# A change to a kernel

A Trainium2 kernel in Tile. Each change is traced through the code before it is run; then its result is given, and at the end why.

## The inputs

From the reference program:

~~~python
D_MODEL = 1024
BATCH = 1
SEQ = 256
DEPTH = 2
N_META = 16
BLOCK = 128
PAD = BLOCK - N_META
MLA_HEADS = 8
MLA_NOPE = 64
MLA_ROPE = 32
MLA_QK = MLA_NOPE + MLA_ROPE
MLA_V = 64
Q_LORA = 384
KV_LORA = 256
ROPE_BASE = 10000.0
FOX_HEADS = 8
FOX_DIM = 64
CONV_WIDTH = 3
D_FF = 4 * D_MODEL
EPS = 1e-6
NEG = -1e30
N_EVEN = (DEPTH + 1) // 2
N_ODD = DEPTH // 2
ATTN_SPLITS = (Q_LORA, KV_LORA, MLA_ROPE, FOX_HEADS * FOX_DIM, FOX_HEADS * FOX_DIM, FOX_HEADS * FOX_DIM, FOX_HEADS)
ATTN_IN = Q_LORA + KV_LORA + MLA_ROPE + 3 * FOX_HEADS * FOX_DIM + FOX_HEADS
MIX_OUT = MLA_HEADS * MLA_V + FOX_HEADS * FOX_DIM
N_MIXERS = 2
N_ATTN_LAYERS = (DEPTH + 1) // 2
N_MLSTM_LAYERS = DEPTH // 2
DA_HEADS = 8
DA_HEAD_DIM = 64
DA_V_DIM = 2 * DA_HEAD_DIM
DA_PROJ = 3 * DA_HEADS * 2 * DA_HEAD_DIM
Q_BLOCK = 128
REL_BUCKETS = 32
REL_MAX_DIST = 128
ML_HEADS = 4
ML_V_DIM = D_MODEL // ML_HEADS
ML_QK_DIM = ML_V_DIM // 2
ML_CHUNK = 64
CONV_WIDTH_2 = 4
D_FF_2 = 4 * D_MODEL
def setup_inputs(seed=0):
    out = dict(first_inputs(seed))
    for name, value in second_inputs(seed + 1).items():
        if name != "x":
            out[name + "_2"] = value
    return out
def setup_inputs(seed=0):
    import zlib
    import numpy as np
    out = dict(_drawn_inputs(seed))
    spreads = {}
    factors = {'g_mix': 3.331,
     'g_mlp': 3.057,
     'g_cq': 8.0,
     'g_ckv': 8.0,
     'g_q_mla': 8.0,
     'g_k_mla': 8.0,
     'g_q_fox': 8.0,
     'g_k_fox': 8.0,
     'b_forget': 64.0,
     'attn_lambda_q1_2': 200.0,
     'attn_lambda_k1_2': 3.395,
     'attn_lambda_q2_2': 23.208,
     'mlstm_norm_2': 13.216,
     'mlstm_b_i_2': 200.0,
     'mlstm_conv_b_2': 200.0,
     'mlstm_head_norm_2': 128.321,
     'rel_bias_2': 4.664,
     'attn_norm_2': 8.0,
     'attn_lambda_k2_2': 8.0,
     'attn_subln_2': 8.0,
     'mlp_norm_2': 8.0,
     'mlstm_conv_w_2': 4.613}
    for name, (base, spread) in spreads.items():
        noise = np.random.default_rng([zlib.crc32(name.encode()), seed]).standard_normal(out[name].shape)
        drawn = base * np.exp(spread * noise) if base else spread * noise
        out[name] = __import__('jax').numpy.asarray(drawn.astype(out[name].dtype))
    for name, factor in factors.items():
        out[name] = (out[name] * factor).astype(out[name].dtype)
    return out
~~~

## The kernel

This version passes the check below. Parts that the changes do not touch are left out, as marked.

~~~python
from contextlib import ExitStack
import concourse.bass as bass
import concourse.tile as tile
from concourse import mybir
F32 = mybir.dt.float32
F32R = mybir.dt.float32r
AF = mybir.ActivationFunctionType
ALU = mybir.AluOpType
AX = mybir.AxisListType
PSUM = bass.MemoryType.PSUM
DRAM = bass.MemoryType.DRAM
P = 128
D = 1024
NC8 = D // P
SEQ = 256
NMETA = 16
T = SEQ + NMETA
NM = 14
TM = T - NM
EPS = 1e-6
NEG = -1e30
LOW = -3.0e38
WBLK = 16
WG = 4
LAMBDA_INIT = 0.2
HOLD = 32
LAG = 4
HOLDN = 32
CUT_ATTN, CUT_DIFF = 4, 5
FOX_ORDER = (4, 5, 6, 7, 0, 1, 2, 3)
FOX_FIRST = 3
TOKCH = ((0, 16), (16, 128), (144, 128))
VEC_COLS = (
# ... lines 34 to 40 left out
VOFF = {}
# ... lines 42 to 45 left out
NVEC = _o
CST_COLS = (
# ... lines 48 to 50 left out
COFF = {}
# ... lines 52 to 55 left out
NCST = _o
BL = 384
X_HOME = 32
U_HOMES = (0, 8, 8, 0)
HOME = 8
BASE_TAGS = ("acc", "sq", "r_lg", "r_y", "r_t")
def queue_behind(tc, later, earlier):
    tc.add_manual_dep(
        later.ins, earlier.ins.name,
        mybir.DependencyInfo(mybir.DependencyClass.NoSync, mybir.DependencyReason.DATA),
        reason="issue order")
def starts_after(tc, later, earlier):
    tc.add_manual_dep(
        later.ins, earlier.ins.name,
        mybir.DependencyInfo(mybir.DependencyClass.Sync, mybir.DependencyReason.DATA),
        reason="both banks free")
class Weights:
    def __init__(self, tc, stream, rawp, wsp):
        self.tc, self.nc, self.stream, self.rawp, self.wsp = tc, tc.nc, stream, rawp, wsp
        self.held = (0, 0, None, None)
        self.pos = 0
        self.shared = False
        self.n = 0
    def _ensure(self):
        nc = self.nc
        if self.pos % WBLK == 0 and self.pos:
            self.raw = self.rawp.tile([P, WBLK * P], F32, name="raw")
            nc.sync.dma_start(self.raw, self.stream[self.pos // WBLK])
        if self.pos % WG == 0:
            o = (self.pos % WBLK) * P
            src = self.raw[:, o:o + WG * P]
            self.hi = self.wsp.tile([P, WG * P], F32R, name="whi")
            self.lo = self.wsp.tile([P, WG * P], F32R, name="wlo")
# ... lines 89 to 97 left out
    def hold(self, act, dve, skip):
        self.held = (self.pos + skip, self.pos + skip + HOLDN, act, dve)
    def first(self, i):
        if i == 0:
            self.raw = self.rawp.tile([P, WBLK * P], F32, name="raw")
        cs = slice(i * WG * P, (i + 1) * WG * P)
        self.nc.sync.dma_start(self.raw[:, cs], self.stream[0][:, cs])
    def one(self):
        self._ensure()
        o = (self.pos % WG) * P
        self.pos += 1
        return self.hi[:, o:o + P], self.lo[:, o:o + P]
    def wide(self):
        assert self.pos % WG == 0
        self._ensure()
        self.pos += WG
        return self.hi, self.lo
class Model:
    def __init__(self, ctx, tc, ins, out, tap=None):
        self.tc, self.nc, self.ins, self.out = tc, tc.nc, ins, out
        nc = self.nc
        self.v, self.s, self.g, self.te = nc.vector, nc.scalar, nc.gpsimd, nc.tensor
        self.tap = tap or (lambda name, ap: None)
        self.cp = ctx.enter_context(tc.tile_pool(name="cp", bufs=1))
        self.bp = ctx.enter_context(tc.tile_pool(name="bp", bufs=2))
        rawp = ctx.enter_context(tc.tile_pool(name="rawp", bufs=3))
        wsp = ctx.enter_context(tc.tile_pool(name="wsp", bufs=6))
        self.pd = ctx.enter_context(tc.tile_pool(name="pd", bufs=3, space=PSUM))
        self.ps = ctx.enter_context(tc.tile_pool(name="ps", bufs=2, space=PSUM))
        self.px = ctx.enter_context(tc.tile_pool(name="px", bufs=2, space=PSUM))
        self.py = ctx.enter_context(tc.tile_pool(name="py", bufs=1, space=PSUM))
        self.W = Weights(tc, ins["wstream"], rawp, wsp)
    def vec(self, name, i=0, p0=0, p1=P):
        o = VOFF[name] + i
        return self.vecs[p0:p1, o:o + 1]
    def cst(self, name, p0=0, p1=P):
        o = COFF[name]
        w = dict(CST_COLS)[name]
        return self.consts[p0:p1, o:o + w]
    def sel(self, rows, h):
        return self.cst("ident", 0, rows)[:, h:h + 1].to_broadcast([rows, P])
    def dtile(self, n, rows=P):
        t = self.pd.tile([P, 512], F32, name="d")
        return t[0:rows, 0:n]
    def xtile(self, n, rows=P):
        t = self.px.tile([P, 512], F32, name="x")
        return t[0:rows, 0:n]
    def stile(self):
        return self.ps.tile([P, 512], F32, name="s")
    def ytile(self, n, rows=P):
        t = self.py.tile([P, 512], F32, name="y")
        return t[0:rows, 0:n]
    def tmp(self, tag, n, rows=P, bufs=None, dt=F32, width=None):
        pool = self.bp if tag in BASE_TAGS else self.tp
        t = pool.tile([P, width or n], dt, tag=tag, name=tag, **({"bufs": bufs} if bufs else {}))
        return t[0:rows, 0:n]
    def mm3(self, pt, w, ah, al, first, last):
        wh, wl = w
        te = self.te
        te.matmul(pt, wh, ah, start=first, stop=False)
        te.matmul(pt, wh, al, start=False, stop=False)
        te.matmul(pt, wl, ah, start=False, stop=last)
    def bank(self, kinds, i, n):
        k = kinds[i] if i < len(kinds) else 'd'
        return {'d': self.dtile, 'x': self.xtile, 'y': self.ytile, 's': lambda n: self.stile()[:, 0:n]}[k](n)
    def group(self, ah, al, n, pt=None):
        if pt is None:
            pt = self.dtile(n)
        K = len(ah)
        for k in range(K):
            self.mm3(pt, self.W.one(), ah[k], al[k], k == 0, k == K - 1)
        return pt
    def split(self, out_h, out_l, src, scale=None):
        if scale is None:
            self.s.activation(out=out_h, in_=src, func=AF.Copy)
            self.v.tensor_tensor(out=out_l, in0=src, in1=out_h.bitcast(F32), op=ALU.subtract)
        else:
            self.s.activation(out=out_h, in_=src, func=AF.Copy, scale=scale)
            self.v.scalar_tensor_tensor(
                out=out_l, in0=src, scalar=scale, in1=out_h.bitcast(F32), op0=ALU.mult, op1=ALU.subtract)
    def rsqrt(self, out, src, scale=1.0, eps=(None, 0.0), mul=1.0, k=-40):
        rows, n = src.shape[0], src.shape[-1]
        lg = self.tmp("r_lg", n, rows, width=T)
        y = self.tmp("r_y", n, rows, width=T)
        t = self.tmp("r_t", n, rows, width=T)
        back = 2.0 ** (k // 2)
        kw = {} if eps[0] is None else {"bias": eps[0][0:rows]}
        self.s.activation(out=lg, in_=src, func=AF.Ln, scale=scale * 2.0 ** k, **kw)
        i1 = self.s.activation(out=y, in_=lg, func=AF.Exp, scale=-0.5)
        self.v.scalar_tensor_tensor(
            out=t, in0=y, scalar=-0.5 * mul * scale * 2.0 ** k * back, in1=y, op0=ALU.mult, op1=ALU.mult)
        self.v.scalar_tensor_tensor(out=t, in0=src, scalar=eps[1], in1=t, op0=ALU.add, op1=ALU.mult)
        i2 = self.v.scalar_tensor_tensor(out=out, in0=t, scalar=1.5 * mul * back, in1=y, op0=ALU.add, op1=ALU.mult)
        return i1, i2
    def eps_for(self, scale):
        return (self.eps, EPS / scale)
    def new_x(self, n, gain):
        self.xn = n
        self.acc = None
        o, pitch = (X_HOME, SEQ) if n == SEQ else (0, T)
        both = [self.xall[:, o + i * pitch:o + i * pitch + n] for i in range(2 * NC8)]
        self.xh, self.xl = both[:NC8], both[NC8:]
    def prep_first(self, c, h, gain, pst):
        n = self.xn
        self.split(self.xh[c], self.xl[c], h, self.vec(gain, c))
        sq = self.tmp("sq", n, width=T, bufs=4)
        if c % 3 == 1:
            self.s.activation(out=sq, in_=h, func=AF.Square)
        else:
            (self.g if c % 3 else self.v).tensor_tensor(out=sq, in0=h, in1=h, op=ALU.mult)
        self.te.matmul(pst, self.ones, sq, start=c == 0, stop=c == NC8 - 1)
# ... lines 209 to 225 left out
    def stats(self, pst=None):
        n = self.xn
        if pst is None:
            pst = self.xtile(n)
            self.v.tensor_tensor(out=self.acc, in0=self.sq7, in1=self.acc, op=ALU.add)
            self.te.matmul(pst, self.ones, self.acc, start=True, stop=True)
        rs = self.cp.tile([P, n], F32, tag="rs", name="rs", bufs=2, padded_shape=[P, T])
        i1, i2 = self.rsqrt(rs, pst, 1.0 / D, self.eps_for(1.0 / D))
        self.W.hold(i1, i2, HOLD)
        self.rs = rs
        return pst
    def tok_rs(self, chunks):
        rt = self.cp.tile([P, 4], F32, tag="rt", name="rt", bufs=2)
        row = self.dp.tile([1, T], F32, name="rs_row", bufs=2)
        end = chunks[-1][0] + chunks[-1][1]
        self.nc.sync.dma_start(row[:, 0:end], self.rs[0:1, 0:end])
        for i, (o, n) in enumerate(chunks):
            self.nc.sync.dma_start(rt[0:n, i:i + 1], row[0, o:o + n].unsqueeze(1))
        return rt
    def mlp(self, hv, n, after, home, extra=None):
        with self.tc.tile_pool(name="mlp", bufs=1) as mp, self.tc.tile_pool(name="mtp", bufs=2) as self.tp:
            self.mp = mp
            rs = self.rs
            K = 4 * NC8
            if home:
                mp.tile([P, home], F32, name="uhome")
            uh = [mp.tile([P, n], F32R, name=f"uh{m}") for m in range(K)]
            ul = [mp.tile([P, n], F32R, name=f"ul{m}") for m in range(K)]
# ... lines 254 to 266 left out
    def finish(self, ah, al, hv):
        te, v, s = self.te, self.v, self.s
        ident = self.cst("ident")
        K = len(ah)
        half = 4 * P
        fgain = self.mp.tile([P, D], F32, name="fgain")
        self.nc.sync.dma_start(fgain, self.ins["fgain"].partition_broadcast(P))
        ss = self.mp.tile([P, 2, 2], F32, name="ss")
        hg = [self.mp.tile([P, D], F32, name=f"hg{i}") for i in range(2)]
        sq = self.mp.tile([P, half], F32, name="hsq")
        part = self.mp.tile([P, 2, 2], F32, name="part")
        rt = self.mp.tile([P, 3, 2], F32, name="frt")
# ... lines 279 to 306 left out
            def passes(i, k):
                pt, ts = pts[i], slice(i * P, i * P + P)
                xh, xl = ah[k][:, ts], al[k][:, ts]
                wh, wl = ws[k]
                te.matmul(pt, xh, wh, start=k == 0, stop=False)
                te.matmul(pt, xh, wl, start=False, stop=False)
                te.matmul(pt, xl, wh, start=False, stop=k == K - 1)
                if k == 0:
                    for c in range(4):
                        te.matmul(pt[:, c * P:c * P + P], hv[4 * b + c][:, ts], ident, start=False, stop=False)
# ... lines 317 to 327 left out
    def project(self, ah, al, hv, n, after, cut=None, spare=False):
        for lo, hi in (((0, cut), (cut, len(ah))) if cut else ((0, len(ah)),)):
            last = hi == len(ah)
            for m in range(NC8):
                pt = self.stile()[:, 0:n] if spare and last and m in (3, 4) else None
                pt = self.group(ah[lo:hi], al[lo:hi], n, pt)
                self.v.tensor_tensor(out=hv[m], in0=pt, in1=hv[m], op=ALU.add)
                if last:
                    after(m)
    def norm_after(self, hv, n, gain, short=False):
        def after(m):
            if m == 0:
                self.new_x(n, gain)
            self.prep(m, hv[m], gain, short)
        return after
    def values(self, ah, al, chunks, evac):
        pts = [self.dtile(512, n) for _, n in chunks]
        K = len(ah)
        for k in range(K):
            wh, wl = self.W.wide()
            for (o, n), pt in zip(chunks, pts):
                xh, xl = ah[k][:, o:o + n], al[k][:, o:o + n]
                self.te.matmul(pt, xh, wh, start=k == 0, stop=False)
                self.te.matmul(pt, xh, wl, start=False, stop=False)
                self.te.matmul(pt, xl, wh, start=False, stop=k == K - 1)
        for i, pt in enumerate(pts):
            evac(i, pt)
    def attention(self, hv):
        with ExitStack() as c2:
            ap = c2.enter_context(self.tc.tile_pool(name="ap", bufs=1))
            self.tp = c2.enter_context(self.tc.tile_pool(name="atp", bufs=2))
# ... lines 359 to 362 left out
            v, s, g, te = self.v, self.s, self.g, self.te
            ident, ones = self.cst("ident"), self.ones
            oh = [ap.tile([P, TM], F32R, name=f"oh{c}") for c in range(8)]
            ol = [ap.tile([P, TM], F32R, name=f"ol{c}") for c in range(8)]
            def latent_proj(nch, cols, ahs, als, n):
                cs = []
                pts = [self.bank("dddss", c if cols == 0 else 2 + c, n) for c in range(nch)]
                K = len(ahs)
# ... lines 371 to 377 left out
                for pt in pts:
                    t = self.tmp("sq8", n, bufs=8, width=T)
                    v.tensor_tensor(out=t, in0=pt, in1=rs[:, cols:], op=ALU.mult)
                    cs.append(t)
                return cs
            def latent_norm(cs, gain, n):
                nch = len(cs)
                pst = self.xtile(n)
                for c in range(nch):
# ... lines 387 to 396 left out
                for c in range(nch):
                    t = cs[c]
                    v.scalar_tensor_tensor(out=t, in0=t, scalar=self.vec(gain, c), in1=b, op0=ALU.mult, op1=ALU.mult)
                    h_ = ap.tile([P, n], F32R, name=f"{gain}h{c}")
                    l_ = ap.tile([P, n], F32R, name=f"{gain}l{c}")
                    self.split(h_, l_, t)
                    oh_.append(h_)
                    ol_.append(l_)
                return oh_, ol_
            lat_kv = latent_proj(2, 0, xh, xl, T)
            lat_q = latent_proj(3, NM, xq, xql, TM)
            self.nc.sync.dma_start(self.consts, self.ins["consts"])
            kvh, kvl = latent_norm(lat_kv, "g_ckv", T)
            cqh, cql = latent_norm(lat_q, "g_cq", TM)
            pm = self.group(xh, xl, T)
            tabq = ap.tile([P, TM], F32, name="tabq")
            g.tensor_scalar(out=tabq, in0=self.cst("tab")[:, NM:], scalar1=self.vec("gq_mla"), scalar2=None, op0=ALU.mult)
            tabk = ap.tile([P, T], F32, name="tabk")
            g.tensor_scalar(out=tabk[64:], in0=self.cst("tab", 64), scalar1=self.vec("gk_rope", 0, 64), scalar2=None, op0=ALU.mult)
            kp = self.tmp("qsq", T)
            v.tensor_tensor(out=kp[64:], in0=pm[64:], in1=rs[64:], op=ALU.mult)
            fl = self.tmp("row", T, 8, bufs=4)
            v.tensor_tensor(out=fl, in0=pm[0:8], in1=rs[0:8], op=ALU.mult)
            sqpe = ap.tile([P, T], F32, name="sqpe")
            s.activation(out=sqpe[64:], in_=kp[64:], func=AF.Square)
            v.tensor_tensor(out=kp[64:], in0=kp[64:], in1=tabk[64:], op=ALU.mult)
            krp = self.xtile(T)
            te.matmul(krp, self.cst("dup", 64), kp[64:], start=True, stop=True)
            krot = tabk
            s.activation(out=krot[64:], in_=krp[64:], func=AF.Copy)
# ... lines 427 to 429 left out
            cumd = self.dp.tile([8, T], F32, name="cumd")
            self.nc.sync.dma_start(cumd, cum)
            sync = self.nc.sync
            fsq = [None] * 8
            fraw = [None] * 8
            kfd = self.dp.tile([16, T], F32, name="kfd")
            def fox_groups(js):
                for j in js:
                    n = T if j >= 4 else TM
                    pt = self.group(xh, xl, T) if j >= 4 else self.group(xq, xql, TM)
                    fraw[j] = ap.tile([P, n], F32, name=f"fqk{j}")
                    fsq[j] = self.tmp("sq8", n, bufs=8, width=T)
                    s.activation(out=fsq[j], in_=pt, func=AF.Square)
                    s.activation(out=fraw[j], in_=pt, func=AF.Copy, scale=self.vec("gk_fox") if j >= 4 else self.gqf8)
            def fox_norm():
                pf = self.xtile(T, 16)
                for i, j in enumerate(FOX_ORDER):
                    dst = pf if j >= 4 else pf[:, NM:]
                    te.matmul(dst, self.cst("self")[:, j * 16:j * 16 + 16], fsq[j], start=i == 0, stop=i == 7)
                fv16 = self.tmp("row", T, 16, bufs=4)
                v.scalar_tensor_tensor(out=fv16, in0=pf, scalar=1.0 / 64, in1=self.epsv, op0=ALU.mult, op1=ALU.add)
                kf = self.tmp("row", T, 16, bufs=4)
                self.rsqrt(kf, fv16)
                sync.dma_start(kfd, kf)
            fox_groups(FOX_ORDER[:FOX_FIRST])
            kss, ksq = [], []
            for j in range(4):
# ... lines 457 to 460 left out
                s.activation(out=q, in_=pt, func=AF.Square)
                kss.append(ks)
                ksq.append(q)
            psk = self.xtile(T, 8)
            for j in range(4):
                te.matmul(psk, self.cst("selk")[:, j * 8:j * 8 + 8], ksq[j], start=j == 0, stop=False)
            te.matmul(psk, self.cst("selpe", 64), sqpe[64:], start=False, stop=True)
            kap = self.tmp("row", T, 8, bufs=4)
            self.rsqrt(kap, psk, 1.0 / 96, self.eps_for(1.0 / 96))
            kapd = self.dp.tile([8, T], F32, name="kapd")
            sync.dma_start(kapd, kap)
            QT = []
            pq = self.ps.tile([P, 512], F32, name="s")
            qm = ap.tile([96, 2, 8], F32, name="qm")
            for h in range(8):
                pt = self.group(cqh, cql, TM)
                qt = ap.tile([P, TM], F32, name=f"qt{h}")
# ... lines 478 to 481 left out
                    te.matmul(pq[:, b * 8 + h:b * 8 + h + 1], q[0:96, 2 + b * P:2 + b * P + P], ones[0:96, 0:1], start=True, stop=True)
                g.tensor_copy(qm[:, :, h], q[0:96, 0:2])
                QT.append(qt)
            te.matmul(pq[0:2, 16:32], ones[0:96, 0:2], qm.rearrange("p t h -> p (t h)"), start=True, stop=True)
            rq = ap.tile([P, 16], F32, name="rq")
            rqm = ap.tile([2, 8], F32, name="rqm")
            self.rsqrt(rq, pq[:, 0:16], 1.0 / 96, self.eps_for(1.0 / 96), mul=-kv_scale)
            ssm = ap.tile([2, 8], F32, name="ssm")
            v.tensor_scalar(out=rqm, in0=pq[0:2, 24:32], scalar1=ident[0:2, 1:2], scalar2=None, op0=ALU.mult)
            v.scalar_tensor_tensor(out=ssm, in0=pq[0:2, 16:24], scalar=ident[0:2, 0:1], in1=rqm, op0=ALU.mult, op1=ALU.add)
            self.rsqrt(rqm, ssm, 1.0 / 96, self.eps_for(1.0 / 96), mul=kv_scale)
            KT = []
            for h in range(8):
                kt = ap.tile([P, T], F32, name=f"kt{h}")
                sync.dma_start(kt, kapd[h].partition_broadcast(P))
                r = 64 * (h % 2)
                v.tensor_tensor(out=kt[0:64], in0=kt[r:r + 64], in1=kss[h // 2][r:r + 64], op=ALU.mult)
                v.tensor_tensor(out=kt[64:], in0=kt[64:], in1=krot[64:], op=ALU.mult)
                KT.append(kt)
            def value_tiles(name):
                vd = ap.tile([P, 512], F32, name=f"{name}d")
                g.memset(vd, 0.0)
                return vd, ap.tile([P, 2, 512], F32, name=name)
            def token_values():
                vd, vt = value_tiles("vm")
                vdr = vd.rearrange("p (c e d) -> p c e d", e=2, d=64)
                def ev(i, pt):
                    if i:
                        s.activation(out=vt[:, i - 1], in_=pt, func=AF.Copy)
                        return
                    pr = pt.rearrange("p (c e d) -> p c e d", e=2, d=64)
                    for e in range(2):
                        s.activation(out=vdr[32 * e:32 * e + 16, :, e], in_=pr[:, :, e], func=AF.Copy)
                self.values(kvh, kvl, TOKCH, ev)
                return vd, vt
            def turned_values():
                vd, vt = value_tiles("vf")
                for c in range(4):
                    pt = self.group(xh, xl, T)
                    t = self.tmp("vft", T)
                    v.tensor_tensor(out=t, in0=pt, in1=rs, op=ALU.mult)
                    x = self.stile()
                    cs = slice(c * P, c * P + P)
                    for i in range(2):
                        te.transpose(x[:, i * P:i * P + P], t[:, 16 + i * P:16 + i * P + P], ident)
                    te.transpose(x[0:16, 2 * P:3 * P], t[:, 0:16], ident)
                    s.activation(out=vt[:, :, cs], in_=x[:, 0:2 * P].rearrange("p (i d) -> p i d", i=2), func=AF.Copy)
                    for e in range(2):
                        s.activation(out=vd[32 * e:32 * e + 16, c * P + 64 * e:c * P + 64 * e + 64],
                                     in_=x[0:16, 2 * P + 64 * e:2 * P + 64 * e + 64], func=AF.Copy)
                return vd, vt
            def minis(score, scale, banks, gate=None):
                sm_ = ap.tile([2, 4, 2, 32], F32, tag="mini_s", name="mini_s")
                g.memset(sm_, 0.0)
                sv = sm_[:, :, :, 0:16]
                bk = {'y': self.ytile, 'x': self.xtile, 'd': self.dtile, 's': lambda n, r: self.stile()[0:r, 0:n]}
                pms = [bk[b](64 * (3 - len(banks)), 2) for b in banks]
                pms = pms if len(pms) == 2 else [pms[0][:, 0:64], pms[0][:, 64:]]
                for e in range(2):
                    pm_ = pms[e].rearrange("p (h k) -> p h k", h=4)
                    for h in range(e, 8, 2):
                        score(pm_[:, h // 2, :], h)
                    if scale is not None:
                        sc_ = scale.rearrange("p (h e) -> p e h", e=2)[:, e].unsqueeze(2).to_broadcast([2, 4, 16])
                        v.tensor_tensor(out=sv[:, :, e], in0=pm_, in1=sc_, op=ALU.mult)
                    else:
                        v.tensor_tensor(out=sv[:, :, e], in0=pm_, in1=gate[:, :, e], op=ALU.subtract)
                mx = ap.tile([2, 4, 2], F32, tag="mini_m", name="mini_m")
                mxb = mx.unsqueeze(3).to_broadcast([2, 4, 2, 16])
                mk = self.cst("mmask", 0, 2).unsqueeze(1).unsqueeze(1).to_broadcast([2, 4, 2, 16])
                v.tensor_tensor(out=sv, in0=sv, in1=mk, op=ALU.add)
                v.tensor_reduce(out=mx, in_=sv, op=ALU.max, axis=AX.X)
                v.tensor_tensor(out=sv, in0=sv, in1=mxb, op=ALU.subtract)
                s.activation(out=sv, in_=sv, func=AF.Exp)
                v.tensor_reduce(out=mx, in_=sv, op=ALU.add, axis=AX.X)
                v.reciprocal(out=mx, in_=mx)
                v.tensor_tensor(out=sv, in0=sv, in1=mxb, op=ALU.mult)
                pt_ = self.ytile(8, 48)
                for j in range(4):
                    te.matmul(pt_[:, 2 * j:2 * j + 2], sm_[:, j].rearrange("p e k -> p (e k)")[:, 0:48], ident[0:2, 0:2], start=True, stop=True)
                res = ap.tile([48, 8], F32, name="mini_p", bufs=2)
                v.tensor_copy(res, pt_)
                return res
            mask = self.cst("maskb")
            p0s = [ap.tile([P, TM], F32, name=f"p0{i}") for i in range(2)]
            for p0 in p0s:
                g.memset(p0, 0.0)
            self.last_reduce = None
            def pair(j, score, scale, masks, vals, mini, oc):
                vd, vt = vals
                mn = self.tmp("mn", 4)
                sm_ = self.tmp("sm", 4)
                rc = self.tmp("rc", 4)
                pn = self.tmp("pn", 112)
                g.memset(pn, 0.0)
                pTs = []
                scs = [self.stile(), self.stile()]
                score(scs, j)
                for e in range(2):
                    h = 2 * j + e
                    sc = scs[e]
                    mk = masks(h)
                    pe_ = self.tmp("pexp", 416, bufs=3)
                    for i, (o, n) in enumerate(((0, 144), (144, 272))):
                        dst = pe_[:, o:o + n]
                        c = 2 * e + i
                        self.last_reduce = v.tensor_tensor_reduce(
                            out=dst, in0=sc[:, o:o + n], in1=mk[i], scale=scale(h, i), scalar=3.0e38,
                            op0=ALU.add, op1=ALU.min, accum_out=mn[:, c:c + 1])
                        s.activation(out=dst, in_=dst, func=AF.Exp, scale=-1.0, bias=mn[:, c:c + 1], accum_out=sm_[:, c:c + 1])
                    r2 = rc[:, 2 * e:2 * e + 2]
                    v.reciprocal(out=r2, in_=sm_[:, 2 * e:2 * e + 2])
                    for i, (o, n) in enumerate(((0, 144), (144, 272))):
                        r = r2[:, i:i + 1]
                        v.tensor_scalar(out=pe_[:, o + 16:o + n], in0=pe_[:, o + 16:o + n], scalar1=r, scalar2=None, op0=ALU.mult)
                        v.tensor_scalar(out=pn[:, i * 64 + e * 32:i * 64 + e * 32 + 16], in0=pe_[:, o:o + 16], scalar1=r, scalar2=None, op0=ALU.mult)
                    x = self.xtile(512)
                    te.transpose(x[:, 0:P], pe_[:, 16:144], ident)
                    te.transpose(x[:, P:2 * P], pe_[:, 160:288], ident)
                    te.transpose(x[:, 2 * P:384], pe_[:, 288:416], ident)
                    pT = self.tmp("pT", 384, bufs=3)
                    s.activation(out=pT, in_=x[:, 0:384], func=AF.Copy)
                    pTs.append(pT)
                p0 = p0s[j % 2]
                v.tensor_copy(p0[0:48, 0:2], mini[:, 2 * j:2 * j + 2])
                bank = self.bank("yxyxyxys", oc, 512)
                mt, po = bank[0:112, 384:512], bank[:, 0:TM]
                te.transpose(mt, pn, ident)
                for i in range(2):
                    s.activation(out=p0[0:48, 2 + i * P:2 + i * P + P], in_=mt[64 * i:64 * i + 48], func=AF.Copy)
                te.matmul(po, vd[:, j * P:j * P + P], p0, start=True, stop=False)
                for i, (o, ks) in enumerate(((2, slice(0, 256)), (130, slice(256, 384)))):
                    for e in range(2):
                        cs = slice((2 * j + e) * 64, (2 * j + e) * 64 + 64)
                        te.matmul(po[64 * e:64 * e + 64, o:], vt[:, i, cs], pTs[e][:, ks], start=False, stop=i == 1)
                self.split(oh[oc], ol[oc], po)
            def score_mla_mini(dst, h):
                te.matmul(dst, QT[h][:, 0:2], KT[h][:, 0:16], start=True, stop=True)
            def score_mla(scs, j):
                for e in range(2):
                    h = 2 * j + e
                    te.matmul(scs[e][:, 0:144], QT[h][:, 2:130], KT[h][:, 0:144], start=True, stop=True)
                    te.matmul(scs[e][:, 144:416], QT[h][:, 130:], KT[h], start=True, stop=True)
            def fox_mm(dst, h, q0, q1, n):
                r = 64 * (h % 2)
                return te.matmul(dst, fraw[h // 2][r:r + 64, q0 - NM:q1 - NM], fraw[4 + h // 2][r:r + 64, 0:n], start=True, stop=True)
            def score_fox_mini(dst, h):
                fox_mm(dst, h, 14, 16, 16)
            def score_fox(scs, j):
                before = None
                for o, n, q0 in ((0, 144, 16), (144, T, 144)):
                    for e in range(2):
                        mm = fox_mm(scs[e][:, o:o + n], 2 * j + e, q0, q0 + P, n)
                        if before is not None:
                            queue_behind(self.tc, mm, before)
                        elif self.last_reduce is not None:
                            starts_after(self.tc, mm, self.last_reduce)
                        before = mm
            def gate_mask(h):
                mk = self.tmp("fmk", 416, bufs=3)
                fb = mk[:, 144:]
                sync.dma_start(fb, cumd[h].partition_broadcast(P))
                g.tensor_tensor(out=mk[:, 0:144], in0=mask[:, T - 144:], in1=fb[:, 0:144], op=ALU.subtract)
                g.tensor_tensor(out=fb, in0=mask, in1=fb, op=ALU.subtract)
                return mk[:, 0:144], fb
            gate2 = ap.tile([2, 4, 2, 16], F32, name="gate2")
            sync.dma_start(gate2, cumd.rearrange("(h e) t -> h e t", e=2)[:, :, 0:16].partition_broadcast(2))
            def fox_scale():
                for j in (4, 0, 5, 1, 6, 2, 7, 3):
                    n = T if j >= 4 else TM
                    bc = self.tmp("fbc", n, bufs=3, width=T)
                    for e in range(2):
                        sync.dma_start(bc[64 * e:64 * e + 64], kfd[2 * j + e, T - n:].partition_broadcast(64))
                    g.tensor_tensor(out=fraw[j], in0=bc, in1=fraw[j], op=ALU.mult)
            vm = token_values()
# ... lines 657 to 659 left out
            for j in range(4):
                pair(j, score_mla, lambda h, i: rq[:, i * 8 + h:i * 8 + h + 1], lambda h: (mask[:, T - 144:], mask), vm, mini_m, j)
            fox_scale()
            mini_f = minis(score_fox_mini, None, "ys", gate2)
            vf = turned_values()
            for j in range(4):
                pair(j, score_fox, lambda h, i: -1.0, gate_mask, vf, mini_f, 4 + j)
            for c in range(8):
                self.tap(f"o{c}", oh[c].bitcast(F32))
            self.W.shared = True
            self.project(oh, ol, hv, TM, self.norm_after(hv, TM, "g_mlp0", True), CUT_ATTN, True)
            self.W.shared = False
    def log_sigmoid_setup(self, x, bias, rows, n):
        a = self.tmp("ls_a", n, rows, width=T, bufs=1)
        v, s = self.v, self.s
        p0 = x.shape[0]
        assert p0 == rows
        v.tensor_scalar(out=x, in0=x, scalar1=bias, scalar2=None, op0=ALU.add)
        s.activation(out=a, in_=x, func=AF.Abs)
        s.activation(out=a, in_=a, func=AF.Exp, scale=-1.0)
        last = s.activation(out=a, in_=a, func=AF.Ln, bias=self.one[0:rows])
        v.scalar_tensor_tensor(out=x, in0=x, scalar=0.0, in1=a, op0=ALU.min, op1=ALU.subtract)
        return last
    def conv(self, hv, hn):
        v, s, g = self.v, self.s, self.g
        with self.tc.tile_pool(name="cvp", bufs=1) as ap, self.tc.tile_pool(name="ctp", bufs=2) as self.tp:
            rs = self.rs
            rs2 = ap.tile([P, TM], F32, name="rs2")
# ... lines 688 to 691 left out
            for c in range(NC8):
# ... lines 693 to 707 left out
                h_ = ap.tile([P, SEQ], F32R, name=f"cvh{c}")
                l_ = ap.tile([P, SEQ], F32R, name=f"cvl{c}")
                self.split(h_, l_, o)
                oh.append(h_)
                ol.append(l_)
            self.project(oh, ol, hn, SEQ, self.norm_after(hn, SEQ, "g_mlp1", True))
    def bias_setup(self):
        v, g, te, nc, ins = self.v, self.g, self.te, self.nc, self.ins
        self.one_p = self.mp
        onehot = self.one_p.tile([32, BL], F32, name="onehot")
        nc.gpsimd.dma_start(onehot, ins["onehot"])
        negrow = self.one_p.tile([8, BL], F32, name="negrow")
        nc.gpsimd.dma_start(negrow, ins["negrow"])
        relb = self.one_p.tile([32, 8], F32, name="relb")
        nc.gpsimd.dma_start(relb, ins["relb"])
        pb = self.xtile(BL, 8)
        te.matmul(pb, relb, onehot, start=True, stop=True)
        br = self.one_p.tile([8, BL], F32, name="br")
        v.scalar_tensor_tensor(out=br, in0=pb, scalar=8.0, in1=negrow, op0=ALU.mult, op1=ALU.add)
        self.brd = self.dp.tile([8, BL], F32, name="brd")
        nc.sync.dma_start(self.brd, br)
        pl = self.xtile(2)
        pr = self.tmp("lamp", 2, 64)
# ... lines 731 to 735 left out
        lam = self.tmp("lam_", 4)
        v.tensor_tensor(out=lam[:, 0:1], in0=le[:, 0:1], in1=le[:, 1:2], op=ALU.subtract)
        v.tensor_scalar(out=lam[:, 0:1], in0=lam[:, 0:1], scalar1=LAMBDA_INIT, scalar2=None, op0=ALU.add)
        v.tensor_scalar(out=lam[:, 1:2], in0=lam[:, 0:1], scalar1=-1.0, scalar2=None, op0=ALU.mult)
        v.tensor_tensor(out=lam[:, 2:3], in0=lam[:, 0:1], in1=lam[:, 1:2], op=ALU.max)
        v.tensor_scalar(out=lam[:, 2:3], in0=lam[:, 2:3], scalar1=1.0, scalar2=None, op0=ALU.max)
        self.cw = self.cp.tile([P, 2], F32, name="cw")
        v.reciprocal(out=self.cw[:, 0:1], in_=lam[:, 2:3])
        v.tensor_tensor(out=self.cw[:, 1:2], in0=lam[:, 1:2], in1=self.cw[:, 0:1], op=ALU.mult)
        self.oeps = self.cp.tile([P, 1], F32, name="oeps")
        self.oeps1 = self.cp.tile([P, 1], F32, name="oeps1")
# ... lines 747 to 750 left out
    def diff(self, hv):
        v, s, g, te, nc = self.v, self.s, self.g, self.te, self.nc
        with self.tc.tile_pool(name="dap", bufs=1) as ap, self.tc.tile_pool(name="dap2", bufs=3) as ap2, self.tc.tile_pool(name="dtp", bufs=2) as self.tp:
# ... lines 754 to 757 left out
            for h in range(8):
                b = ap.tile([P, SEQ], F32, name=f"bt{h}")
                row = self.brd[h, 0:SEQ]
                nc.sync.dma_start(b, bass.AP(tensor=row.tensor, offset=row.offset, ap=[[1, P], [1, SEQ]]))
                bt.append(b)
            sub8 = ap.tile([P, 1], F32, name="sub8")
            v.tensor_scalar(out=sub8, in0=self.vec("subln"), scalar1=1.0 - LAMBDA_INIT, scalar2=None, op0=ALU.mult)
            ident = self.cst("ident")
            oh = [ap.tile([P, SEQ], F32R, name=f"doh{c}") for c in range(8)]
            ol = [ap.tile([P, SEQ], F32R, name=f"dol{c}") for c in range(8)]
            vt = [[None, None], [None, None]]
            def maps(h):
                half = h // 4
                if h % 4 == 0:
                    def ev(i, pt):
                        vt[half][i] = ap.tile([P, 512], F32, name=f"dv{half}{i}")
                        s.activation(out=vt[half][i], in_=pt, func=AF.Copy, scale=rt[:, i:i + 1])
                    self.values(self.xh, self.xl, chunks, ev)
                qk = []
                for nm in ("dq", "dk"):
                    pt = self.group(self.xh, self.xl, SEQ, self.bank("dy", 2 * h + (nm == "dk"), SEQ))
                    t = ap2.tile([P, SEQ], F32, name=nm)
                    v.tensor_tensor(out=t, in0=pt, in1=rs, op=ALU.mult)
                    qk.append(t)
                q, k = qk
                fl = bt[h][:, 0:SEQ]
# ... lines 784 to 790 left out
                sm_ = self.tmp("dsm", 4)
                pe_ = self.tmp("dpe", 768)
                for m in range(2):
                    for i, (src, o, n, mk) in enumerate((
                            (sm2[m][:, 0:P], m * P, P, b8[:, P:]),
                            (sm2[m][:, P:P + SEQ], 256 + m * SEQ, SEQ, b8))):
                        dst = pe_[:, o:o + n]
                        c = m * 2 + i
                        v.tensor_tensor_reduce(
                            out=dst, in0=src, in1=mk, scale=-0.125, scalar=3.0e38,
                            op0=ALU.add, op1=ALU.min, accum_out=mn[:, c:c + 1])
                        s.activation(out=dst, in_=dst, func=AF.Exp, scale=-1.0, bias=mn[:, c:c + 1], accum_out=sm_[:, c:c + 1])
# ... lines 803 to 808 left out
                for i, (o0, o1, o, n) in enumerate(((0, P, 0, P), (SEQ, 2 * SEQ, P, SEQ))):
                    (g, v)[i].tensor_scalar(out=pe_[:, o1:o1 + n], in0=pe_[:, o1:o1 + n], scalar1=rc[:, 2 + i:3 + i], scalar2=None, op0=ALU.mult)
                    v.scalar_tensor_tensor(out=at[:, o:o + n], in0=pe_[:, o0:o0 + n], scalar=rc[:, i:i + 1],
                                           in1=pe_[:, o1:o1 + n], op0=ALU.mult, op1=ALU.add)
# ... lines 813 to 841 left out
    def mlstm(self, hv):
        v, s, g, te, nc = self.v, self.s, self.g, self.te, self.nc
        with self.tc.tile_pool(name="map", bufs=1) as ap, self.tc.tile_pool(name="mltp", bufs=2) as self.tp:
# ... lines 845 to 848 left out
            ig = ap.tile([4, SEQ], F32, name="ig")
            v.tensor_tensor(out=ig, in0=pg[0:4], in1=rs[0:4], op=ALU.mult)
            v.tensor_scalar(out=ig, in0=ig, scalar1=self.vec("b_i", 0, 0, 4), scalar2=None, op0=ALU.add)
            lf = ap.tile([4, SEQ], F32, name="lf")
# ... lines 853 to 855 left out
            def sigmoid(out, in_):
                sig.append(s.activation(out=out, in_=in_, func=AF.Sigmoid))
                queue_behind(self.tc, sig[-1], ls)
            bb = ap.tile([4, SEQ], F32, name="bb")
# ... lines 860 to 862 left out
            mj = ap.tile([4, SEQ], F32, name="mj")
            v.tensor_tensor_scan(out=mj, data0=lf, data1=ig, initial=0.0, op0=ALU.add, op1=ALU.max)
            aa = ap.tile([4, SEQ + P], F32, name="aa")
            v.tensor_tensor(out=aa[:, 0:SEQ], in0=ig, in1=bb, op=ALU.subtract)
            v.tensor_scalar(out=aa[:, SEQ:], in0=aa[:, 0:P], scalar1=bb[:, P - 1:P], scalar2=None, op0=ALU.add)
            bm = ap.tile([4, SEQ], F32, name="bm")
            v.tensor_tensor(out=bm, in0=bb, in1=mj, op=ALU.subtract)
            em = ap.tile([4, SEQ], F32, name="em")
            self.s.activation(out=em, in_=mj, func=AF.Exp, scale=-1.0)
            rows = self.dp.tile([1, 8 * SEQ], F32, name="gate_rows")
# ... lines 873 to 875 left out
            bmb = ap.tile([P, 4, SEQ], F32, name="bmb")
            emb = ap.tile([P, 4, SEQ], F32, name="emb")
            nc.sync.dma_start(bmb, rows[0, 0:4 * SEQ].partition_broadcast(P).rearrange("p (h t) -> p h t", h=4))
            nc.sync.dma_start(emb, rows[0, 4 * SEQ:].partition_broadcast(P).rearrange("p (h t) -> p h t", h=4))
            bmc = ap.tile([P, 4, SEQ], F32, name="bmc")
# ... lines 881 to 883 left out
            at = ap.tile([P, 12], F32, name="at")
            def gate_columns():
                pa = self.xtile(12)
                for i in range(3):
                    te.matmul(pa[:, i * 4:i * 4 + 4], aa[:, i * P:i * P + P], ident[0:4, 0:4], start=True, stop=True)
                v.tensor_copy(at, pa)
            qk, og = [None] * 8, []
            for i in range(16):
# ... lines 892 to 898 left out
                if i % 2 == 0:
                    v.tensor_tensor(out=x[:, 0:SEQ], in0=pt, in1=rs, op=ALU.mult)
                    t = ap.tile([P, SEQ], F32, name=f"mlo{c}")
# ... lines 902 to 914 left out
                t = ap.tile([P, SEQ], F32, name=f"mlqk{c}")
# ... lines 916 to 921 left out
    def mlstm_heads(self, hv, ap, rt, qk, og, bmb, bmc, emb, at, ld):
        v, s, g, te, nc = self.v, self.s, self.g, self.te, self.nc
        chunks = ((0, P), (P, P))
        ident, causal = self.cst("ident"), self.cst("causal")
        vt = [[None, None], [None, None]]
        def vals(half):
            def ev(i, pt):
                vt[half][i] = ap.tile([P, 512], F32, name=f"mv{half}{i}")
                s.activation(out=vt[half][i], in_=pt, func=AF.Copy, scale=rt[:, i:i + 1])
            self.values(self.xh, self.xl, chunks, ev)
        oh = [ap.tile([P, SEQ], F32R, name=f"moh{c}") for c in range(8)]
        ol = [ap.tile([P, SEQ], F32R, name=f"mol{c}") for c in range(8)]
        qscale = float(P) ** -0.5
        def weigh(dst, sc, l0, l1):
            te.matmul(dst, l0, sc[:, 0:SEQ], start=True, stop=False)
            te.matmul(dst[:, P:], l1, sc[:, SEQ:], start=False, stop=True)
        def exp(**kw):
            queue_behind(self.tc, s.activation(**kw), ld)
        def scores(h):
# ... lines 941 to 947 left out
            sc = ap.tile([P, 384], F32, name=f"ml_sc{h}")
# ... lines 949 to 954 left out
            rd = ap.tile([P, SEQ], F32, name=f"ml_rd{h}")
# ... lines 956 to 984 left out
    def run(self):
        nc, tc, ins = self.nc, self.tc, self.ins
        v, s, g = self.v, self.s, self.g
        with ExitStack() as ctx:
            self.dp = ctx.enter_context(tc.tile_pool(name="dp", bufs=1, space=DRAM))
            self.nc.scalar.preload_act_table_set("natural_log_exp_and_others")
            cp = self.cp
            self.vecs = cp.tile([P, NVEC], F32, name="vecs")
            nc.sync.dma_start(self.vecs, ins["vecs"])
            ht = [cp.tile([P, T], F32, name=f"ht{c}") for c in range(NC8)]
# ... lines 995 to 998 left out
            self.consts = cp.tile([P, NCST], F32, name="consts")
            self.ones = cp.tile([P, P], F32, name="ones")
            v.memset(self.ones, 1.0)
            self.onesrow = cp.tile([8, T], F32, name="onesrow")
            g.memset(self.onesrow, 1.0)
            self.eps = cp.tile([P, 1], F32, name="eps")
            v.memset(self.eps, EPS * 2.0 ** -40)
            self.one = cp.tile([P, 1], F32, name="one")
            v.memset(self.one, 1.0)
            self.gqf8 = cp.tile([P, 1], F32, name="gqf8")
            v.tensor_scalar(out=self.gqf8, in0=self.vec("gq_fox"), scalar1=0.125, scalar2=None, op0=ALU.mult)
            cp.tile([P, HOME], F32, name="home")
            self.xall = cp.tile([P, 2 * NC8 * T], F32R, name="xall")
# ... lines 1012 to 1016 left out
            self.epsv = cp.tile([16, T], F32, name="epsv")
# ... lines 1018 to 1041 left out
def build(tc, ins, out, tap=None):
    with ExitStack() as ctx:
        Model(ctx, tc, ins, out, tap).run()
# ... lines 1045 to 1050 left out
    def group(w, cols):
        w = w[:, cols]
        for k in range(w.shape[0] // P):
            tiles.append(w[k * P:(k + 1) * P])
    def wide(w, c0):
        for k in range(w.shape[0] // P):
            for i in range(4):
                tiles.append(w[k * P:(k + 1) * P, c0 + i * P:c0 + (i + 1) * P])
    def cols(c0, n=P):
        return slice(c0, c0 + n)
    def mlp(up, down, turned=False):
        for m in range(32):
            group(up, cols(m * P))
        if turned:
            wide(down, 0)
            wide(down, 512)
            return
        for m in range(8):
            group(down, cols(m * P))
    def proj(w, cut=None):
        for part in ((w[:cut * P], w[cut * P:]) if cut else (w,)):
            for m in range(8):
                group(part, cols(m * P))
# ... lines 1074 to 1086 left out
    def fox(js):
        for j in js:
            group(wi, cols(o_fk + (j - 4) * P if j >= 4 else o_fq + j * P))
# ... lines 1090 to 1140 left out
    def put(name, rows, arr):
        arr = arr.reshape(arr.shape[0], -1)
        vecs[rows:rows + arr.shape[0], VOFF[name]:VOFF[name] + arr.shape[1]] = arr
    def chunked(vec):
        return vec.reshape(-1, P).T
# ... lines 1146 to 1172 left out
    def cput(name, arr, r0=0):
        consts[r0:r0 + arr.shape[0], COFF[name]:COFF[name] + arr.shape[1]] = arr
# ... lines 1175 to 1212 left out
def kernel(**inputs):
# ... lines 1214 to 1219 left out
    for name, arr in packed.items():
        arr = np.ascontiguousarray(arr)
        arrays[f"in_{name}_dram"] = arr
        ins[name] = nc.dram_tensor(f"in_{name}_dram", arr.shape, mybir.dt.from_np(arr.dtype), kind="ExternalInput").ap()
    out = nc.dram_tensor("out_0_dram", (SEQ, D), F32, kind="ExternalOutput").ap()
# ... lines 1225 to 1230 left out
~~~

## The check

Each version is built for the chip and then run in the instruction-level simulator with its race detector on. The run must end, and the outputs must be finite and agree with the reference within bounds. A version can fail by a data race, a semaphore race, a deadlock, NaN or inf, wrong values, a read of memory that it has not written, or a refusal by the build. The simulator fills memory that was never written with NaN and refuses most reads of bytes that still belong to an earlier tile. Tile gives a tile its slot at its first write; tiles of one tag take their slots in the order in which the code first writes them, while other ready work may be reordered; a deadlock over slots is found when the kernel is built. The race detector takes semaphore waits and drains, with what follows from them, as order. Queue order serves between TensorE's matmuls and transposes, except in the row-tile case below; on another engine it does not order a compute instruction's write after an earlier compute instruction's read, whatever the distance. It also counts as data races, when nothing orders them, two engines on one PSUM bank and 32-partition quadrant, reads included; two matmuls from different row tiles of one tiling mode into one bank and quadrant; and two Pool instructions in which different Q7 cores both read or both write the same 16 partitions, the cores being counted from each operand's start partition. A wait on an engine's compute instruction covers its earlier compute instructions. Most reads of SBUF or PSUM bytes last written under another tensor's name are refused, padding included.

## Change 1, to the kernel above

~~~diff
--- before.py
+++ after.py
@@ -469,7 +469,19 @@
             self.rsqrt(kap, psk, 1.0 / 96, self.eps_for(1.0 / 96))
             kapd = self.dp.tile([8, T], F32, name="kapd")
             sync.dma_start(kapd, kap)
-            QT = []
+            mask = self.cst("maskb")
+            QT, KT = [], []
+            def gate_mask(h):
+                if h < 3:
+                    mk = self.tmp("fmk", 416, bufs=3)
+                    m0, fb = mk[:, 0:144], mk[:, 144:]
+                else:
+                    m0, fb = QT[h - 3][:, 0:144], KT[h - 3]
+                sync.dma_start(fb, cumd[h].partition_broadcast(P))
+                g.tensor_tensor(out=m0, in0=mask[:, T - 144:], in1=fb[:, 0:144], op=ALU.subtract)
+                g.tensor_tensor(out=fb, in0=mask, in1=fb, op=ALU.subtract)
+                return m0, fb
+            gmasks = []
             pq = self.ps.tile([P, 512], F32, name="s")
             qm = ap.tile([96, 2, 8], F32, name="qm")
             for h in range(8):
@@ -482,6 +494,9 @@
                     te.matmul(pq[:, b * 8 + h:b * 8 + h + 1], q[0:96, 2 + b * P:2 + b * P + P], ones[0:96, 0:1], start=True, stop=True)
                 g.tensor_copy(qm[:, :, h], q[0:96, 0:2])
                 QT.append(qt)
+                if h % 2:
+                    if len(gmasks) < 3:
+                        gmasks.append(gate_mask(len(gmasks)))
             te.matmul(pq[0:2, 16:32], ones[0:96, 0:2], qm.rearrange("p t h -> p (t h)"), start=True, stop=True)
             rq = ap.tile([P, 16], F32, name="rq")
             rqm = ap.tile([2, 8], F32, name="rqm")
@@ -490,7 +505,6 @@
             v.tensor_scalar(out=rqm, in0=pq[0:2, 24:32], scalar1=ident[0:2, 1:2], scalar2=None, op0=ALU.mult)
             v.scalar_tensor_tensor(out=ssm, in0=pq[0:2, 16:24], scalar=ident[0:2, 0:1], in1=rqm, op0=ALU.mult, op1=ALU.add)
             self.rsqrt(rqm, ssm, 1.0 / 96, self.eps_for(1.0 / 96), mul=kv_scale)
-            KT = []
             for h in range(8):
                 kt = ap.tile([P, T], F32, name=f"kt{h}")
                 sync.dma_start(kt, kapd[h].partition_broadcast(P))
@@ -562,18 +576,17 @@
                 res = ap.tile([48, 8], F32, name="mini_p", bufs=2)
                 v.tensor_copy(res, pt_)
                 return res
-            mask = self.cst("maskb")
             p0s = [ap.tile([P, TM], F32, name=f"p0{i}") for i in range(2)]
-            for p0 in p0s:
-                g.memset(p0, 0.0)
+            pns = [ap.tile([P, P], F32, name=f"pn{i}") for i in range(2)]
+            for t in p0s + pns:
+                g.memset(t, 0.0)
             self.last_reduce = None
             def pair(j, score, scale, masks, vals, mini, oc):
                 vd, vt = vals
                 mn = self.tmp("mn", 4)
                 sm_ = self.tmp("sm", 4)
                 rc = self.tmp("rc", 4)
-                pn = self.tmp("pn", 112)
-                g.memset(pn, 0.0)
+                pn = pns[j % 2]
                 pTs = []
                 scs = [self.stile(), self.stile()]
                 score(scs, j)
@@ -594,7 +607,9 @@
                     for i, (o, n) in enumerate(((0, 144), (144, 272))):
                         r = r2[:, i:i + 1]
                         v.tensor_scalar(out=pe_[:, o + 16:o + n], in0=pe_[:, o + 16:o + n], scalar1=r, scalar2=None, op0=ALU.mult)
-                        v.tensor_scalar(out=pn[:, i * 64 + e * 32:i * 64 + e * 32 + 16], in0=pe_[:, o:o + 16], scalar1=r, scalar2=None, op0=ALU.mult)
+                    v.tensor_tensor(out=pn.rearrange("p (i c) -> p i c", i=2)[:, :, e * 32:e * 32 + 16],
+                                    in0=pe_[:, 0:288].rearrange("p (i c) -> p i c", i=2)[:, :, 0:16],
+                                    in1=r2.unsqueeze(2).to_broadcast([P, 2, 16]), op=ALU.mult)
                     x = self.xtile(512)
                     te.transpose(x[:, 0:P], pe_[:, 16:144], ident)
                     te.transpose(x[:, P:2 * P], pe_[:, 160:288], ident)
@@ -606,7 +621,7 @@
                 v.tensor_copy(p0[0:48, 0:2], mini[:, 2 * j:2 * j + 2])
                 bank = self.bank("yxyxyxys", oc, 512)
                 mt, po = bank[0:112, 384:512], bank[:, 0:TM]
-                te.transpose(mt, pn, ident)
+                te.transpose(mt, pn[:, 0:112], ident)
                 for i in range(2):
                     s.activation(out=p0[0:48, 2 + i * P:2 + i * P + P], in_=mt[64 * i:64 * i + 48], func=AF.Copy)
                 te.matmul(po, vd[:, j * P:j * P + P], p0, start=True, stop=False)
@@ -637,13 +652,6 @@
                         elif self.last_reduce is not None:
                             starts_after(self.tc, mm, self.last_reduce)
                         before = mm
-            def gate_mask(h):
-                mk = self.tmp("fmk", 416, bufs=3)
-                fb = mk[:, 144:]
-                sync.dma_start(fb, cumd[h].partition_broadcast(P))
-                g.tensor_tensor(out=mk[:, 0:144], in0=mask[:, T - 144:], in1=fb[:, 0:144], op=ALU.subtract)
-                g.tensor_tensor(out=fb, in0=mask, in1=fb, op=ALU.subtract)
-                return mk[:, 0:144], fb
             gate2 = ap.tile([2, 4, 2, 16], F32, name="gate2")
             sync.dma_start(gate2, cumd.rearrange("(h e) t -> h e t", e=2)[:, :, 0:16].partition_broadcast(2))
             def fox_scale():
@@ -660,10 +668,11 @@
             for j in range(4):
                 pair(j, score_mla, lambda h, i: rq[:, i * 8 + h:i * 8 + h + 1], lambda h: (mask[:, T - 144:], mask), vm, mini_m, j)
             fox_scale()
+            gmasks += [gate_mask(h) for h in range(3, 8)]
             mini_f = minis(score_fox_mini, None, "ys", gate2)
             vf = turned_values()
             for j in range(4):
-                pair(j, score_fox, lambda h, i: -1.0, gate_mask, vf, mini_f, 4 + j)
+                pair(j, score_fox, lambda h, i: -1.0, lambda h: gmasks[h], vf, mini_f, 4 + j)
             for c in range(8):
                 self.tap(f"o{c}", oh[c].bitcast(F32))
             self.W.shared = True
~~~

### Trace

1. The diff in order:
 - Hunk 1: `mask`, `QT, KT` and `gate_mask` are defined before the Q loop. For h < 3 it uses tag "fmk" (3 bufs). Otherwise it uses `QT[h - 3][:, 0:144]` and `KT[h - 3]`.
 - Hunk 2: the Q loop calls `gate_mask` on odd h, up to three times.
 - Hunk 3: the later `KT = []` goes.
 - Hunk 4: tag "pn" is replaced by two persistent `pns` [128,128] in `ap`, zeroed once and picked by `j % 2`.
 - Hunk 5: four small DVE `tensor_scalar` per pair become two 3-D `tensor_tensor`.
 - Hunk 6: the transpose reads `pn[:, 0:112]`.
 - Hunk 7: the old `gate_mask` goes.
 - Hunk 8: masks 3 to 7 are built after `fox_scale()`, and `masks` becomes `lambda h: gmasks[h]`.

2. Names and trip counts. The Q loop reaches odd h = 1, 3, 5, 7. `len(gmasks)` is 0, 1, 2, 3 there, so masks 0, 1, 2 are made and h = 7 adds none. The list then gains h = 3..7, giving eight entries with index equal to head. The fox pairs ask for h = 2j+e, 0..7. `KT` is the same list object that the K loop appends to, and `gate_mask` indexes it only for h >= 3, when it holds eight tiles. No lookup fails.

3. Sources of the early masks. `cumd` is written by `self.nc.sync.dma_start(cumd, cum)` well above the new call. `self.consts` is loaded above, before `tabq` uses it. Both are Tile tensors, so the DMA read of `cumd[h]` and the Pool read of `mask` carry waits on their writers. The masks' first bytes: the DMA fills all 272 columns of `fb`, and the first Pool op fills 144 columns of `m0`. Both are complete before any reduce reads them.

4. Can the "fmk" ring deadlock? It has three slots and now exactly three tiles, first written at h = 1, 3, 5 and last read in fox pairs 0 (heads 0, 1) and 1 (head 2). No fourth tile of that tag exists, so nobody waits for a slot. The longer lifetime blocks no other tag, since the slots belong to this tag. `self.tp` is the attention pool throughout, and the tag keeps its 416-column size.

5. Reused storage, head 3: `m0 = QT[0][:, 0:144]`, `fb = KT[0]`. Shapes: QT is [128, 258], so 144 fits; KT is [128, 272], equal to `fb`. Head 7 uses QT[4], KT[4]. Is any MLA reader still to come in program order? `score_mla` reads QT[h], KT[h] for h 0..7 within the four MLA pairs, all written before the new line. `score_mla_mini` feeds `mini_m`, an argument to those pairs, so its call is earlier too, although lines 657-659 are left out. The fox scores read `fraw` only. The DMA into KT[0] thus follows the PE reads and DVE writes as a tracked WAR/WAW with a semaphore, and the Pool write of QT[0] follows the PE reads in the same way.

6. Does reuse break the name rule? Mask bytes are written under the names qt0, kt0, and so on, and read through slices of those same tensors. No slot changes hands. All 128 partitions of `fb` are rewritten by the broadcast DMA, and all 128 of the first 144 columns of `m0` by Pool. Columns 144..257 of QT are not read afterwards.

7. Pool cores. Both `g.tensor_tensor` operands start at partition 0 in every call, so core k handles 16k..16k+15 for reads and writes alike. New neighbours such as `g.tensor_copy(qm[:, :, h], q[0:96, 0:2])` and the `g.tensor_tensor` in `fox_scale` start at 0 as well. The second mask op overwrites `fb` after the first reads its 144 columns; this is a same-engine WAR inside Tile's access history, for which Tile emits the wait. All operands are in SBUF, as the Trainium skill's PSUM page requires for GpSimd.

8. Could the sync queue stall in a cycle? The DMA for head 3 waits for MLA pair PE reads. Ahead of it are `fox_scale` DMAs, whose "fbc" slots (3) are released by Pool multiplies. Pool's multiplies need kfd and fraw, both earlier. The MLA pairs need no later sync DMA other than weight loads, which feed program-earlier groups. Work for mask 3 depends only backwards. No cycle is found.

9. The new multiply. `pn.rearrange("p (i c) -> p i c", i=2)` has c = 64; the slice gives columns e*32..e*32+15 and 64+e*32 onwards. For e = 0 these are 0..15, 64..79; for e = 1, 32..47, 96..111. The old formula i*64+e*32 gives the same. `pe_[:, 0:288]` with i = 2 has c = 144, giving 0..15 and 144..159, the old `pe_[:, o:o+16]`. `r2` broadcast gives reciprocal i over its 16 columns. Shapes are all [128, 2, 16].

10. Was the move past the loop harmful? The loop's `tensor_scalar` writes 16..143 and 160..415, disjoint from the columns read. Both SBUF inputs start in quadrant 0, so the different-quadrant hazard of the Vector engine does not arise. fp32 multiply matches the old arithmetic.

11. Stale contents of `pn`. It was cleared each pair before. Now the gaps 16..31, 48..63, 80..95 and 112..127 are zeroed once and never written, while the 64 used columns are all rewritten by e = 0 and e = 1 before the transpose. Pair 2 rewrites pns[0] after pair 0's transpose read it: PE read then DVE write, with a tracked wait. Pair 4 (fox j = 0) takes pns[0] again after MLA j = 2. The DVE's first write waits on the Pool memset.

12. The transpose operand is [128, 112] and its output is `bank[0:112, 384:512]`, so the shape is unchanged. Rows read from `mt` are 0..47 and 64..111, within 112.

13. Fox reduce operands. `mk[0]` is 144 wide, `mk[1]` 272, matching `sc[:, o:o + n]`. The score ring, `starts_after` and `last_reduce` are unchanged, so the bank order of `scs` still rests on the same waits. Removing the per-pair memset removes the wait of pn's DVE writes on Pool, replaced by the one-time memset dependency.

14. Space. Pn was 2 × 448 = 896 bytes; `pns` is 2 × 512 = 1024. Growth is 128 bytes per partition, with the pool total not formable from the printed lines. The masks add nothing.

15. Weighing: the riskiest access is the DMA into `KT[h - 3]` together with Pool's write into `QT[h - 3]`. It closes because `gmasks += ...` follows the last MLA `pair` call and both tensors are tracked by name. Indices, zero gaps and slots all agree. The remaining doubt is the small growth and the unseen lines. The forecast is that it passes.

Verdict before the run: it passes the check (chance of passing: 88 in 100).

### Result

The version passed the check.

## Why change 1 passed

A near version was refused by the build:

~~~text
ValueError: Not enough space for pool "atp" with 34 kb per partition, max_allocated=0 in MemoryType.SB. There was 26.53125 kb per partition left
  Pool allocated at kernel.py:358
  line 1229, in kernel: build(tc, ins, out)
  line 1046, in build: with ExitStack() as ctx:
~~~

From that version to this one:

~~~diff
--- before.py
+++ after.py
@@ -471,12 +471,16 @@
             sync.dma_start(kapd, kap)
             mask = self.cst("maskb")
+            QT, KT = [], []
             def gate_mask(h):
-                mk = ap.tile([P, 416], F32, name=f"fmk{h}")
-                fb = mk[:, 144:]
+                if h < 3:
+                    mk = self.tmp("fmk", 416, bufs=3)
+                    m0, fb = mk[:, 0:144], mk[:, 144:]
+                else:
+                    m0, fb = QT[h - 3][:, 0:144], KT[h - 3]
                 sync.dma_start(fb, cumd[h].partition_broadcast(P))
-                g.tensor_tensor(out=mk[:, 0:144], in0=mask[:, T - 144:], in1=fb[:, 0:144], op=ALU.subtract)
+                g.tensor_tensor(out=m0, in0=mask[:, T - 144:], in1=fb[:, 0:144], op=ALU.subtract)
                 g.tensor_tensor(out=fb, in0=mask, in1=fb, op=ALU.subtract)
-                return mk[:, 0:144], fb
-            QT, gmasks = [], []
+                return m0, fb
+            gmasks = []
             pq = self.ps.tile([P, 512], F32, name="s")
             qm = ap.tile([96, 2, 8], F32, name="qm")
@@ -491,5 +495,7 @@
                 g.tensor_copy(qm[:, :, h], q[0:96, 0:2])
                 QT.append(qt)
-                gmasks.append(gate_mask(h))
+                if h % 2:
+                    if len(gmasks) < 3:
+                        gmasks.append(gate_mask(len(gmasks)))
             te.matmul(pq[0:2, 16:32], ones[0:96, 0:2], qm.rearrange("p t h -> p (t h)"), start=True, stop=True)
             rq = ap.tile([P, 16], F32, name="rq")
@@ -500,5 +506,4 @@
             v.scalar_tensor_tensor(out=ssm, in0=pq[0:2, 16:24], scalar=ident[0:2, 0:1], in1=rqm, op0=ALU.mult, op1=ALU.add)
             self.rsqrt(rqm, ssm, 1.0 / 96, self.eps_for(1.0 / 96), mul=kv_scale)
-            KT = []
             for h in range(8):
                 kt = ap.tile([P, T], F32, name=f"kt{h}")
@@ -664,4 +669,5 @@
                 pair(j, score_mla, lambda h, i: rq[:, i * 8 + h:i * 8 + h + 1], lambda h: (mask[:, T - 144:], mask), vm, mini_m, j)
             fox_scale()
+            gmasks += [gate_mask(h) for h in range(3, 8)]
             mini_f = minis(score_fox_mini, None, "ys", gate2)
             vf = turned_values()
~~~

Space decides this case, as the builder's message shows. The near version gave each head its own mask: `mk = ap.tile([P, 416], F32, name=f"fmk{h}")`. That is 416 × 4 = 1664 bytes per partition, and eight of them take 13312 bytes, exactly 13 KiB of `ap`. The next pool then needed 34 KiB and found 26.53125.

This version moves heads 0 to 2 back to `self.tmp("fmk", 416, bufs=3)`, which adds 4.875 KiB to "atp". The other five masks use existing bytes: `m0, fb = QT[h - 3][:, 0:144], KT[h - 3]`. By the printed sizes "atp" becomes 38.875 KiB against 39.53125 KiB left, so it fits with 0.65625 KiB (672 bytes) to spare.

The reuse could most easily have broken data instead. Heads 3 to 7 overwrite QT[0] to QT[4] and KT[0] to KT[4], which MLA pairs read. `gmasks += [gate_mask(h) for h in range(3, 8)]` stands after the last MLA `pair`, and the fox scores read only `fraw`. The tensors keep their names, so Tile tracks the overwrites against those reads. The three ring tiles have three slots, so their long lives, into fox pairs 0 and 1, never make a fourth tile wait.

The trace in hindsight. The forecast was right. Steps 4, 5 and 6 decided it: three "fmk" tiles for three slots, and the dead QT and KT tensors reused under their own names. Step 14 counted 128 bytes of growth correctly and left the pool total open. The near version's message now allows that total: the margin is 672 bytes here, and was 800 bytes in the kernel before the change. The growth therefore used part of a real margin below 1 KiB. Step 5 rested partly on left-out lines for where the MLA `minis` call stands, and step 3 on Tile's tracking of `cumd`. The pass settles both for the simulator and the build; a chip run was not run.

To carry over. When tiles are made early and held long, multiply their bytes by their number against the space left for the next pool; when dead tensors are reused to save that space, check that the overwrite is written after their last reader and that ring tiles held at the same time do not outnumber their slots.
